# A change to a kernel

A Trainium2 kernel in Tile. Each change is traced through the code before it is run; then its result is given, and at the end why.

## The inputs

From the reference program:

~~~python
D_MODEL = 2048
BATCH = 1
SEQ = 512
DEPTH = 1
DEC_BATCH = 8
DEC_SEQ = 1
PAST_LEN = 4096
PAGE_SIZE = 128
MIX_WIDTH = D_MODEL
DN_WIDTH = MIX_WIDTH // 2
DN_HEADS = 8
DN_HEAD_DIM = DN_WIDTH // DN_HEADS
CONV_W = 4
CHUNK = 64
POOL_WIDTH = MIX_WIDTH - DN_WIDTH
POOL_WINDOWS = (2, 4, 8, 16)
N_POOL_GROUPS = len(POOL_WINDOWS)
POOL_GROUP = POOL_WIDTH // N_POOL_GROUPS
POOL_BUF = max(POOL_WINDOWS) - 1
D_FF = -(-8 * D_MODEL // (3 * 256)) * 256
IN_COLS = 4 * DN_WIDTH + 2 * DN_HEADS + POOL_WIDTH
EPS = 1e-6
kernel_name = "hymba_gdn_pool_decoder_step"
_drawn_inputs = setup_inputs
def setup_inputs(seed: int = 0) -> dict:
    key = jax.random.key(seed)
    ks = jax.random.split(key, 20)
    f32 = jnp.float32
    def nrm(k, shape, scale):
        return jax.random.normal(k, shape, f32) * scale
    x_prompt = nrm(ks[0], (BATCH, SEQ, D_MODEL), 1.0)
    x_sample = nrm(ks[1], (DEC_BATCH, DEC_SEQ, D_MODEL), 1.0)
    state_delta = nrm(ks[2], (DEPTH, DEC_BATCH, DN_HEADS, DN_HEAD_DIM, DN_HEAD_DIM), DN_HEAD_DIM ** -0.5)
    state_conv = nrm(ks[3], (DEPTH, DEC_BATCH, CONV_W - 1, 3 * DN_WIDTH), 1.0)
    state_pool = nrm(ks[4], (DEPTH, DEC_BATCH, POOL_BUF, POOL_WIDTH), 1.0)
    norm_mix = 1.0 + nrm(ks[5], (DEPTH, D_MODEL), 0.02)
    w_in = nrm(ks[6], (DEPTH, D_MODEL, IN_COLS), D_MODEL ** -0.5)
    conv_w = nrm(ks[7], (DEPTH, CONV_W, 3 * DN_WIDTH), CONV_W ** -0.5)
    a_log = jnp.log(jax.random.uniform(ks[8], (DEPTH, DN_HEADS), f32, 1.0, 16.0))
    dt = jnp.exp(jax.random.uniform(ks[9], (DEPTH, DN_HEADS), f32, math.log(1e-3), math.log(1e-1)))
    dt_bias = dt + jnp.log(-jnp.expm1(-dt))
    dn_norm = 1.0 + nrm(ks[10], (DEPTH, DN_HEAD_DIM), 0.02)
    w_pool = nrm(ks[11], (DEPTH, N_POOL_GROUPS, POOL_GROUP, POOL_GROUP), POOL_GROUP ** -0.5)
    pool_scale = 1.0 + nrm(ks[12], (DEPTH, POOL_WIDTH), 0.1)
    w_out = nrm(ks[13], (DEPTH, MIX_WIDTH, D_MODEL), (2 * DEPTH * MIX_WIDTH) ** -0.5)
    norm_ffn = 1.0 + nrm(ks[14], (DEPTH, D_MODEL), 0.02)
    w_gate_up = nrm(ks[15], (DEPTH, D_MODEL, 2 * D_FF), D_MODEL ** -0.5)
    w_down = nrm(ks[16], (DEPTH, D_FF, D_MODEL), (2 * DEPTH * D_FF) ** -0.5)
    norm_final = 1.0 + nrm(ks[17], (D_MODEL,), 0.02)
    return {"x_prompt": x_prompt, "x_sample": x_sample,
            "state_delta": state_delta, "state_conv": state_conv, "state_pool": state_pool,
            "norm_mix": norm_mix, "w_in": w_in, "conv_w": conv_w, "a_log": a_log,
            "dt_bias": dt_bias, "dn_norm": dn_norm, "w_pool": w_pool, "pool_scale": pool_scale,
            "w_out": w_out, "norm_ffn": norm_ffn, "w_gate_up": w_gate_up, "w_down": w_down,
            "norm_final": norm_final}
def setup_inputs(seed=0):
    import zlib
    import numpy as np
    out = dict(_drawn_inputs(seed))
    spreads = {}
    factors = {'dn_norm': 8.0, 'norm_ffn': 5.457, 'norm_final': 2.816}
    for name, (base, spread) in spreads.items():
        noise = np.random.default_rng([zlib.crc32(name.encode()), seed]).standard_normal(out[name].shape)
        drawn = base * np.exp(spread * noise) if base else spread * noise
        out[name] = __import__('jax').numpy.asarray(drawn.astype(out[name].dtype))
    for name, factor in factors.items():
        out[name] = (out[name] * factor).astype(out[name].dtype)
    return out
~~~

## The kernel

This version passes the check below. Parts that the changes do not touch are left out, as marked.

~~~python
from contextlib import ExitStack
import concourse.bass as bass
import concourse.tile as tile
from concourse import mybir
from concourse._compat import with_exitstack
from concourse.masks import make_identity
F32 = mybir.dt.float32
F32R = mybir.dt.float32r
I32 = mybir.dt.int32
AF = mybir.ActivationFunctionType
ALU = mybir.AluOpType
AX = mybir.AxisListType
PSUM = bass.MemoryType.PSUM
DRAM = bass.MemoryType.DRAM
P = 128
D = 2048
KT = D // P
NB = 8
SEQ = 512
NTOK = NB + SEQ
H = 8
NCH = 4
# ... lines 23 to 26 left out
CHUNKS = ((0, 264), (264, 520))
HALF = NTOK // 2
FP = FT // 2
SIZES = (7, 7, 8)
HG = 8
BUFS = {
    "ext": 2, "y": 1, "ys": 2, "g3": 3, "junk": 1, "ss": 2, "rr": 2, "nb": 1, "u": 1, "tm": 2, "xt_": 1, "uu": 2,
# ... lines 34 to 37 left out
class Weave:
    def __init__(self):
        self.tracks, self.wait, self.now = ([], []), [0, 0], 0
    def add(self, task, track=0, delay=0):
        self.tracks[track].append((task, self.now + delay))
    def step(self):
        self.now += 1
        for i, tasks in enumerate(self.tracks):
            self.wait[i] -= 1
            while tasks and self.wait[i] <= 0 and self.now >= tasks[0][1]:
                n = next(tasks[0][0], None)
                if n is None:
# ... lines 50 to 52 left out
    def finish(self, track):
        while self.tracks[track]:
            self.step()
@with_exitstack
def decoder_kernel(ctx, tc, x_prompt, x_sample, state_delta, state_conv, state_pool, norm_mix, w_in,
# ... lines 58 to 61 left out
    te, act, dve, pool, sp = nc.tensor, nc.scalar, nc.vector, nc.gpsimd, nc.sync
    const = ctx.enter_context(tc.tile_pool(name="const", bufs=1))
    dram = ctx.enter_context(tc.tile_pool(name="dram", bufs=1, space=DRAM))
    ps_mm = ctx.enter_context(tc.tile_pool(name="ps_mm", bufs=3, space=PSUM))
    ps_dn = ctx.enter_context(tc.tile_pool(name="ps_dn", bufs=5, space=PSUM))
    wpl = ctx.enter_context(tc.tile_pool(name="wpl", bufs=3))
    xs_ = ExitStack()
    xpl = xs_.enter_context(tc.tile_pool(name="xpl", bufs=1))
    mpl = ctx.enter_context(tc.tile_pool(name="mpl", bufs=1, side="right"))
    c1s = ExitStack()
    c1 = c1s.enter_context(tc.tile_pool(name="c1", bufs=1, side="right"))
    def pst():
        return ps_dn.tile([P, 512], F32, tag="dn", name="dn")
    ident = const.tile([P, P], F32, name="ident")
    make_identity(nc, ident)
    ones = const.tile([P, P], F32, name="ones")
    pool.memset(ones, 1.0)
    triu = c1.tile([P, P], F32, name="triu")
    pool.affine_select(out=triu, in_=ones, compare_op=ALU.is_ge, fill=0.0, base=0,
                       pattern=[[1, P]], channel_multiplier=-1)
    stril = c1.tile([P, P], F32, name="stril")
    pool.affine_select(out=stril, in_=ones, compare_op=ALU.is_gt, fill=0.0, base=0,
# ... lines 84 to 89 left out
    pool.affine_select(out=striu, in_=ones, compare_op=ALU.is_gt, fill=0.0, base=0,
# ... lines 91 to 93 left out
    for q in range(4):
        r = slice(32 * q, 32 * q + 32)
        pool.tensor_copy(i32[r, :], ident[r, r])
# ... lines 97 to 101 left out
    xh = xpl.tile([P, KT, NTOK], F32R, name="xh")
    xl = xpl.tile([P, KT, NTOK], F32R, name="xl")
    mixa = mpl.tile([P, 8, NTOK], F32, name="mixa")
    mixb = mpl.tile([P, 8, NTOK], F32, name="mixb")
    mix = [mixa[:, k, :] for k in range(8)] + [mixb[:, k, :] for k in range(8)]
    xhk = [xh[:, k, :] for k in range(KT)]
    xlk = [xl[:, k, :] for k in range(KT)]
    xs_d = dram.tile([KT, P, NTOK], F32, name="xs_d")
    h_d = dram.tile([KT, P, NTOK], F32, name="h_d")
    a_d = dram.tile([FP, P, 8, HALF], F32, name="a_d")
    weave = Weave()
    def granule(view, k0, n, mcols, parts=None):
# ... lines 114 to 119 left out
        def cut(eng, r=slice(0, f)):
            if eng is act:
# ... lines 122 to 124 left out
        if parts is None:
# ... lines 126 to 144 left out
    def accumulators():
        return [ps_mm.tile([P, c1 - c0], F32, tag="mm", name="mm") for c0, c1 in CHUNKS]
# ... lines 147 to 172 left out
    def part(hk, half, k0=0, k1=8):
        return (mixa, mixb)[hk][:, k0:k1, HALF * half:HALF * half + HALF]
    def subtract(dst, a, b, eng=dve):
        n = dst.shape[1]
        for r in (slice(0, n // 2), slice(n // 2, n)):
            eng.tensor_tensor(dst[:, r, :], a[:, r, :], b[:, r, :], op=ALU.subtract)
# ... lines 179 to 183 left out
    def pow_mhalf(out, src):
        n = src.shape[0]
        pool.tensor_tensor(out, src, mhalf[:n, :src.shape[1]], op=ALU.pow)
# ... lines 187 to 196 left out
    wba_raw = c1.tile([P, KT, 16], F32, name="wba_raw")
    wba = c1.tile([P, KT, 32], F32R, name="wba")
# ... lines 199 to 211 left out
    pre = pres.enter_context(tc.tile_pool(name="pre", bufs=1))
    ccs = pre.tile([P, NB, 24], F32, name="ccs")
    def columns():
        ext = pre.tile([P, 3 + SEQ], F32, tag="ext", name="ext", bufs=2)
# ... lines 216 to 223 left out
    with tc.tile_pool(name="ph0", bufs=2) as ph0, tc.high_priority(offset=10 * AHEAD), tc.manual_schedule():
        pr0 = ph0.tile([KT, P], F32, name="pr0", bufs=1)
        pr1 = ph0.tile([112, P], F32, name="pr1", bufs=1)
        pr2 = ph0.tile([32, P], F32, name="pr2", bufs=1)
        ss0 = ph0.tile([P, 10], F32, name="ss0", bufs=1)
        rs0 = ph0.tile([P, 8], F32, name="rs0", bufs=1)
        rb = ph0.tile([P, NTOK], F32, name="rb", bufs=1)
        sel = ph0.tile([P, NB], F32, name="sel", bufs=1)
        xts = [ph0.tile([P, D if ti else P], F32, name=f"xt{ti}", bufs=1) for ti in range(5)]
        def span(ti):
            return slice(NB + P * (ti - 1), NB + P * ti) if ti else slice(0, NB)
        def square_sums(ti, eng, cols=slice(0, D), j=0):
            src, out = xts[ti][:, cols], ss0[:, 2 * ti + j:2 * ti + j + 1]
            sq = ph0.tile([P, D // 2 if j else D], mybir.dt.bfloat16, name=f"sq{j}", bufs=1)[:, :src.shape[1]]
            if eng is act:
                act.activation(sq, src, AF.Square, accum_out=out)
            else:
                dve.scalar_tensor_tensor(sq, src, 1.0, src, op0=ALU.mult, op1=ALU.mult, accum_out=out)
        def roots(ti, parts=1):
# ... lines 243 to 246 left out
            pow_mhalf(r, s)
        def diagonal(ti):
            dg = ph0.tile([P, P], F32, name="dg")
            dve.tensor_scalar(dg, ident, rs0[:, ti:ti + 1], None, op0=ALU.mult)
            return dg
        def spread(dg):
            pb = pst()
            te.matmul(pb[:, :P], ones, dg, start=True, stop=True)
# ... lines 255 to 257 left out
        class Block:
# ... lines 259 to 264 left out
            def turn(self):
                self.pt = pt = pst()
                for kk in range(2):
                    for t in range(2):
                        c = 256 * kk + P * t
                        te.transpose(pt[:, c:c + P], xts[1 + 2 * self.ci + t][:, (self.k + kk) * P:(self.k + kk + 1) * P],
                                     ident)
            def fetch(self):
                act.copy(self.raw, self.pt.rearrange("p (k c) -> p k c", k=2))
            def norm(self, n=None):
                if not n:
                    self.xm = ph0.tile([P, 2, 256], F32, name="xm", bufs=4)
                c = slice(0, 256) if n is None else slice(P * n, P * n + P)
                r = slice(self.cols.start + c.start, self.cols.start + c.stop)
                for kk in range(2):
                    dve.scalar_tensor_tensor(self.xm[:, kk, c], self.pt[:, 256 * kk + c.start:256 * kk + c.stop],
                                             nmix(self.k + kk), rb[:, r], op0=ALU.mult, op1=ALU.mult)
# ... lines 282 to 288 left out
        w_first = weights(win_view(1024), KT, parts)
        w_second = weights(win_view(1024 + P), KT // 2, parts)
        raw3 = wpl.tile([P, HG * P], F32, tag="raw", name="raw")
        hi3, lo3 = (ph0.tile([P, HG * P], F32R, name=f"{x}3", bufs=1) for x in ("hi", "lo"))
# ... lines 293 to 309 left out
        sp.dma_start(adt[:, 0:H], a_log[0:1, :].broadcast_to([P, H]))
        sp.dma_start(adt[:, H:2 * H], dt_bias[0:1, :].broadcast_to([P, H]))
        pool.affine_select(out=sel, in_=ones[:, 0:NB], compare_op=ALU.is_ge, fill=0.0, base=0,
                           pattern=[[-KT, NB]], channel_multiplier=1)
        pool.affine_select(out=sel, in_=sel, compare_op=ALU.is_ge, fill=0.0, base=KT - 1,
                           pattern=[[KT, NB]], channel_multiplier=-1)
# ... lines 316 to 318 left out
        half = slice(0, D // 2), slice(D // 2, D)
# ... lines 320 to 322 left out
        def second(ci, j):
            if acc_second[ci] is None:
                acc_second[ci] = ps_mm.tile([P, CHUNKS[ci][1] - CHUNKS[ci][0]], F32, tag="mm", name="mm")
            for k in (2 * j, 2 * j + 1):
                step(acc_second, w_second, xhk, xlk, ci, k)
        def spill(kg):
            m, r = (mixa, mixb)[kg // 2], slice(4 * (kg % 2), 4 * (kg % 2) + 4)
            pool.dma_start(xs_d[4 * kg:4 * kg + 4].rearrange("k p c -> p k c"), m[:, r, :])
# ... lines 331 to 333 left out
        te.transpose(ptp[:, 0:KT], pr0, ident[:KT, :KT])
        pt0 = pst()
        te.transpose(pt0[:, 0:P], xts[0], ident)
        roots(1, 2)
        square_sums(0, act, slice(0, P))
        dve.tensor_copy(prm[:, 96:112], ptp[:, 0:KT])
        sb = ph0.tile([P, P], F32, name="sb", bufs=1)
        dve.tensor_scalar(sb, ones, ss0[:, 0:1], None, op0=ALU.mult)
        pb = pst()
        te.matmul(pb[:, :NB], sb, sel, start=True, stop=True)
        for h in range(2):
            act.copy((mixa, mixb)[h][:, :, 0:NB],
                     pt0[:, 0:P].rearrange("p (b k) -> p k b", k=KT)[:, 8 * h:8 * h + 8, :])
        dve.tensor_scalar(rb[:, 0:NB], pb[:, :NB], 1.0 / D, EPS, op0=ALU.mult, op1=ALU.add)
        pow_mhalf(rb[:, 0:NB], rb[:, 0:NB])
# ... lines 349 to 361 left out
        xms = ph0.tile([P, KT, NB], F32, name="xms", bufs=1)
        for h in range(2):
            r = slice(8 * h, 8 * h + 8)
            dve.tensor_tensor(xms[:, r, :], (mixa, mixb)[h][:, :, 0:NB],
                              prm[:, 96 + 8 * h:104 + 8 * h].rearrange("p (k o) -> p k o", o=1)
                              .broadcast_to([P, 8, NB]), op=ALU.mult)
        on_all(2, pb2)
        B[0].norm(1)
        dve.tensor_tensor(xms, xms, rb[:, 0:NB].rearrange("p (o b) -> p o b", o=1).broadcast_to([P, KT, NB]),
# ... lines 371 to 431 left out
        te.transpose(ptq[:, 0:112], pr1, ident[:112, :112])
# ... lines 433 to 435 left out
        te.transpose(ptq[:, 0:25], pr2[:25, :], ident[:25, :25])
# ... lines 437 to 441 left out
    with ExitStack() as p1:
        p1.enter_context(tc.manual_schedule(engines={mybir.EngineType.PE}))
        gt = p1.enter_context(tc.tile_pool(name="gt", bufs=1))
        d1 = p1.enter_context(tc.tile_pool(name="d1", bufs=1))
        def d1tile(tag, shape, name, dtype=F32):
            return (pre if tag == "ext" else d1).tile(shape, dtype, tag=tag, name=name, bufs=BUFS[tag])
        def scratch(*tags):
            width = {"nb": 1024, "u": 1024}
            tiles = [[d1tile(t, [P, width.get(t, SEQ)], "sc_" + t), 0] for t in tags]
            def take(n):
                for x in tiles:
# ... lines 453 to 463 left out
        def gates():
            take = scratch("aq", "g3")
            bas = d1tile("s0", [32, NTOK], "bas")
            for c0, c1 in CHUNKS:
                pa = pst()[:32, :c1 - c0]
                for k in range(KT):
                    te.matmul(pa, wba[:, k, :], xh[:, k, c0:c1], start=(k == 0), stop=False)
                    te.matmul(pa, wba[:, k, :], xl[:, k, c0:c1], start=False, stop=(k == KT - 1))
# ... lines 472 to 475 left out
            pt = pst()
            for c in range(NCH):
                te.transpose(pt[:, 32 * c:32 * c + 32], bas[:, NB + P * c:NB + P * (c + 1)], ident[:32, :32])
            pt2 = pst()
            te.transpose(pt2[:NB, 0:32], bas[:, 0:NB], ident[:32, :32])
            bt2 = take(160).rearrange("p (c j) -> p c j", c=5)
            dve.memset(bt2[:, 4, :], 0.0)
            dve.tensor_copy(bt2[:, 0:4, :], pt[:, 0:128].rearrange("p (c j) -> p c j", c=4))
# ... lines 484 to 498 left out
            dve.tensor_tensor(ax, bt[:, :, 8:16], db.rearrange("p (o h) -> p o h", o=1).broadcast_to([P, 5, H]),
# ... lines 500 to 513 left out
            dve.scalar_tensor_tensor(gtok, ax, -1.0, al.rearrange("p (o h) -> p o h", o=1).broadcast_to([P, 5, H]),
# ... lines 515 to 520 left out
            te.matmul(pg[:, 64:96], ones, g4, start=True, stop=True)
# ... lines 522 to 537 left out
            dve.tensor_tensor(ds_, es.rearrange("p a (h o) -> p (a h) o", o=1).broadcast_to([NB, 2 * H, NB]),
                              ident[:NB, :NB].rearrange("p (o b) -> p o b", o=1).broadcast_to([NB, 2 * H, NB]),
# ... lines 540 to 542 left out
            te.matmul(pe_[:, 0:128], ones[:NB, :], ds_.rearrange("p a b -> p (a b)"), start=True, stop=True)
# ... lines 544 to 568 left out
        def turned(dst, pieces):
            for r0, tiles in pieces:
                pt = pst()
                n = 0
                for t in tiles:
                    m = t.shape[0]
                    te.transpose(pt[:, n:n + m], t, ident[:m, :m])
                    n += m
                dve.tensor_copy(dst[:, r0:r0 + n], pt[:, :n])
                yield 1
        def states():
# ... lines 580 to 586 left out
            for i in range(3):
                wv = prm[:, i * 24:(i + 1) * 24].rearrange("p (t o) -> p t o", o=1).broadcast_to([P, 24, NB])
                sv = sct[:, :, i, :].rearrange("p b t -> p t b")
                if i == 0:
                    pool.tensor_tensor(scv, sv, wv, op=ALU.mult)
                else:
                    pool.tensor_tensor(tm, sv, wv, op=ALU.mult)
# ... lines 594 to 622 left out
        def bc3(a):
            return a.rearrange("p (c o) -> p c o", o=1).broadcast_to([P, NCH, P])
        def ck(c):
            return slice(P * c, P * (c + 1))
        def qkv_tile(sec, h, out, ext=None):
            t = sec * 8 + h
            if ext is None:
                ext = columns()
                product(weights(win_view(sec * 1024 + h * P), KT), xhk, xlk,
# ... lines 632 to 638 left out
        def decay(h):
            gcb = d1tile("g3", [P, SEQ], "gcb")
            sp.dma_start(gcb, gcr_d[h:h + 1, :].broadcast_to([P, SEQ]))
# ... lines 642 to 647 left out
        def squares(src, ss):
            junk = d1tile("junk", [P, P], "junk")
            for c in range(NCH):
                act.activation(junk, src[:, ck(c)], AF.Square, accum_out=ss[:, c:c + 1])
        def keys(h):
# ... lines 653 to 659 left out
            for c in range(NCH):
                te.transpose(ktp[:, ck(c)], kT[:, ck(c)], ident)
            ss = d1tile("ss", [P, NCH], "ss")
            squares(ktp, ss)
            dve.tensor_scalar(ss, ss, EPS, None, op0=ALU.add)
            rr = d1tile("rr", [P, NCH], "rr")
            pow_mhalf(rr, ss)
# ... lines 667 to 669 left out
            dve.tensor_tensor(ik, ss, rr, op=ALU.mult)
# ... lines 671 to 683 left out
        def eliminate(b):
# ... lines 685 to 691 left out
            for t in range(31, 0, -1):
# ... lines 693 to 695 left out
                dve.tensor_tensor(tv, nb[:, 0:t, t:t + 1].broadcast_to([64, t, w]),
                                  u[:, t:t + 1, t:32].broadcast_to([64, t, w]), op=ALU.mult)
# ... lines 698 to 703 left out
        def delta(h, qT, vT):
# ... lines 705 to 718 left out
            for c in range(NCH):
                te.transpose(qtp[:, ck(c)], qT[:, ck(c)], ident)
            ss = d1tile("ss", [P, NCH], "ss")
            squares(qtp, ss)
            dve.tensor_scalar(ss, ss, EPS, None, op0=ALU.add)
            fq = d1tile("fq", [P, NCH], "fq")
            pow_mhalf(fq, ss)
# ... lines 726 to 729 left out
            for it in range(3):
# ... lines 731 to 744 left out
                if it == 1:
                    vtp = pst()
                    for c in range(NCH):
                        te.transpose(vtp[:, ck(c)], vT[:, ck(c)], ident)
# ... lines 749 to 753 left out
            for c in range(NCH):
                if S is None:
# ... lines 756 to 772 left out
                if S is None:
# ... lines 774 to 777 left out
                te.matmul(op_[:, ck(c)], aq[:, ck(c)], W, start=(S is None), stop=True)
# ... lines 779 to 787 left out
            pow_mhalf(ro, so)
# ... lines 789 to 792 left out
        def gate(h, on):
            otp = pst()
            for c in range(NCH):
                te.transpose(otp[:, ck(c)], on[:, ck(c)], ident)
            yield 1
            dve.scalar_tensor_tensor(mix[h][:, NB:NTOK], otp, dnw, mix[h][:, NB:NTOK], op0=ALU.mult, op1=ALU.mult)
        smp = {}
        def sample_norms():
# ... lines 801 to 803 left out
            dve.tensor_tensor(ys, ccs.rearrange("p b t -> p t b"),
                              prm[:, 72:96].rearrange("p (t o) -> p t o", o=1).broadcast_to([P, 24, NB]), op=ALU.mult)
# ... lines 806 to 809 left out
            kk, qq = kqs[:, :, :, 0], kqs[:, :, :, 1]
            sq = take(192).rearrange("p (a h b) -> p a h b", a=3, h=H)
            pool.tensor_tensor(sq[:, 0], kk, kk, op=ALU.mult)
            pool.tensor_tensor(sq[:, 1], qq, qq, op=ALU.mult)
            pool.tensor_tensor(sq[:, 2], kk, qq, op=ALU.mult)
            yield 8
            pn = pst()
            te.matmul(pn[:, 0:192], ones, sq.rearrange("p a h b -> p (a h b)"), start=True, stop=True)
            nv = take(128)
            dve.tensor_scalar(nv, pn[:, 0:128], EPS, None, op0=ALU.add)
            kqd = take(HB)
            dve.tensor_copy(kqd, pn[:, 128:192])
# ... lines 822 to 824 left out
            dve.tensor_tensor(kns, kk, rn[:, 0:64].rearrange("p (h b) -> p h b", h=H), op=ALU.mult)
# ... lines 826 to 836 left out
        def sample_out():
# ... lines 838 to 856 left out
            te.matmul(po[:, 0:HB], ones, t1, start=True, stop=True)
# ... lines 858 to 864 left out
            te.transpose(pu[:HB, 0:P], us, ident)
# ... lines 866 to 869 left out
        def conv_out():
            for half in range(2):
                pt = pst()
                te.transpose(pt[:96, 0:P], ccs[:, 4 * half:4 * half + 4, :].rearrange("p b t -> p (b t)"), ident)
                st = d1tile("st", [P, P], "st")
                dve.tensor_copy(st[:96, :], pt[:96, 0:P])
# ... lines 876 to 879 left out
            pt = pst()
            te.transpose(pt[:72, 0:P], ccp.rearrange("p j t -> p (j t)"), ident)
            st = d1tile("st", [P, P], "st")
            dve.tensor_copy(st[:72, :], pt[:72, 0:P])
            sp.dma_start(nc_prompt[0, 0].rearrange("j (t p) -> (j t) p", p=P), st[:72, :])
        def z_tile(h):
            w = weights(win_view(3072 + h * P), KT)
            def evict(ci, c0, c1, acc):
                act.activation(mix[h][:, c0:c1], acc, AF.Silu)
            product(w, xhk, xlk, evict)
        wpv = w_pool[0].rearrange("g (k p) c -> p g k c", p=P)
        def pool_tile(t, operands):
            gi = t // 2
            win = 2 << gi
            w = weights(win_view(4112 + t * P), KT)
# ... lines 895 to 906 left out
            while d < win:
# ... lines 908 to 913 left out
            pw = d1tile("s2", [P, NTOK], "pw")
            dve.scalar_tensor_tensor(pw[:, NB:NTOK], cur[:, 15:527], 1.0 / win, pe0[:, 15:527],
# ... lines 916 to 921 left out
        def pool_mix(gi, dh, dl):
            hi, lo = granule(wpv[:, gi], 0, 2, 256)
            yield 1
            for mo in range(2):
                w = [(hi[:, k, mo * P:(mo + 1) * P], lo[:, k, mo * P:(mo + 1) * P]) for k in range(2)]
                m = 8 + 2 * gi + mo
                for ci, (c0, c1) in enumerate(CHUNKS):
# ... lines 929 to 931 left out
                    with tc.high_priority(offset=AHEAD):
                        act.activation(mix[m][:, c0:c1], acc[ci], AF.Copy, scale=pscale(m - 8))
                    yield 1
        def pool_out():
            pt = pst()
            te.transpose(pt[:64, 0:P], pcs.rearrange("p b t -> p (b t)"), ident)
            st = d1tile("st", [P, P], "st")
            dve.tensor_copy(st[:64, :], pt[:64, 0:P])
# ... lines 940 to 942 left out
            pt = pst()
            te.transpose(pt[:120, 0:P], pcp.rearrange("p j t -> p (j t)"), ident)
            st = d1tile("st", [P, P], "st")
            dve.tensor_copy(st[:120, :], pt[:120, 0:P])
# ... lines 947 to 977 left out
        def operands(t):
            gi = t // 2
            if gi not in splits:
                tags = ("ext", "ext") if gi == 3 else (("aq", "vs"), ("qts", "xt_"))[gi % 2]
                dh = [d1tile(x, [P, NTOK], "dh", F32R) for x in tags]
                dl = [d1tile("kd", [P, NTOK], "dl", F32R) for _ in range(2)]
# ... lines 984 to 992 left out
        for k in order[:14]:
            split(xhk[k], xlk[k], mix[k])
        w = weights(w_out[0].rearrange("(k p) c -> p k c", p=P)[:, :, 8 * P:9 * P], KT)
        acc_out = [ps_mm.tile([P, HALF], F32, tag="mm", name="mm") for _ in range(3)]
        def step_out(i, half):
            k = order[i]
            (wh, wl), c = w[k], slice(HALF * half, HALF * half + HALF)
            acc = acc_out[2 if half else k // 8]
            start, stop = i == 0 or not half and i == 8, i == KT - 1 or not half and i == 7
# ... lines 1002 to 1004 left out
        for i in range(KT + SKEW):
            if i == 14:
                weave.finish(1)
                for k in order[14:]:
                    split(xhk[k], xlk[k], mix[k])
            if i < KT:
# ... lines 1011 to 1018 left out
    def stacked(name, bufs=1, side="left"):
        stack = ExitStack()
        return stack, stack.enter_context(tc.tile_pool(name=name, bufs=bufs, side=side, reuse_waits="tile"))
    f12s, f12 = stacked("f12", side="right")
    def form_tiles(pool_, name):
        return tuple(pool_.tile([P, 8, HALF], F32R, name=name + x) for x in "hl")
# ... lines 1025 to 1028 left out
    sqa = p2a.tile([P, NTOK], F32, name="sqa")
    rb2 = p2a.tile([P, NTOK], F32, name="rb2")
    p2s, p2 = stacked("p2", side="right")
    cm = p2.tile([P, 3, HALF], F32, name="cmo")
    wov = w_out[0].rearrange("(k p) c -> p k c", p=P)
    forms = {"B11": (xh[:, 0:8, 0:HALF], xl[:, 0:8, 0:HALF]), "B21": (xh[:, 8:16, 0:HALF], xl[:, 8:16, 0:HALF]),
             "B22": (xh[:, 8:16, HALF:], xl[:, 8:16, HALF:]), "T1": (xh[:, 0:8, HALF:], xl[:, 0:8, HALF:]),
             "T2": b11, "T3": b21, "T4": form_tiles(t4p, "t4o")}
    wgv = w_gate_up[0].rearrange("(k p) c -> p k c", p=P)
    FORM = {"M1": ("A11", "B11"), "M2": ("A12", "B21"), "M3": ("S4", "B22"), "M4": ("A22", "T4"),
            "M5": ("S1", "T1"), "M6": ("S2", "T2"), "M7": ("S3", "T3")}
    FIRST = ("M1", "M2", "M4", "M7", "M6", "M5", "M3")
    LASTLY = ("M1", "M7", "M6", "M5", "M3", "M2", "M4")
    STEADY = ("M1", "M4", "M7", "M6", "M5", "M2", "M3")
    fb = mixb.rearrange("p k c -> p (k c)")
    quarters = mixa[:, 0:4, :].rearrange("p k c -> p (k c)").rearrange("p (q c) -> p q c", q=8)
    rows = [mix[m] for m in (4, 5, 10, 11, 12, 13, 14, 15)]
    def load_raw(src, t=None):
        if t is None:
# ... lines 1048 to 1064 left out
    class Pair:
        def __init__(self, view, out):
            self.view, self.out, self.raw, self.w, self.bank, self.between = view, out, {}, {}, {}, {}
# ... lines 1068 to 1077 left out
        def multiply(self, n):
            self.bank[n] = self.take()
            w, form = FORM[n]
            k0 = 0
            for k, task in self.between.get(n, ()):
                if k > k0:
                    passes(self.bank[n], self.w[w], form, stop=False, ks=range(k0, k))
                task()
                k0 = k
            passes(self.bank[n], self.w[w], form, ks=range(k0, self.w[w][0].shape[1]))
        def take(self):
            return pst()[:, :HALF]
        def combine(self, n):
            m1, u2, u3 = (cm[:, q, :] for q in range(3))
            b = self.bank
            if n == "M1":
                act.copy(m1, b[n])
            elif n == "M6":
                dve.tensor_tensor(u2, m1, b[n], op=ALU.add)
                dve.tensor_tensor(u3, u2, b["M7"], op=ALU.add)
                self.out(1, 0, u3, b["M4"])
# ... lines 1099 to 1101 left out
            elif n == "M2":
# ... lines 1103 to 1105 left out
        def plain(self, hook):
            w = self.w
            a, (b0, *c) = [pst()[:, :HALF] for _ in range(2)], [pst()[:, :HALF] for _ in range(3)]
# ... lines 1109 to 1120 left out
            passes(c[0], w["A12"], "B22", start=False)
            b1 = pst()[:, :HALF]
            passes(b1, w["A22"], "B21")
            hook(3)
            self.out(0, 1, cm[:, 0, :], c[0])
            self.out(1, 0, cm[:, 1, :], b1)
            passes(c[1], w["A22"], "B22", start=False)
            hook(4)
            self.out(1, 1, cm[:, 1, :], c[1])
    class LastPair(Pair):
        def __init__(self, view, to, done):
            super().__init__(view, None)
            self.to, self.done = to, done
        def take(self):
            return ps_mm.tile([P, HALF], F32, tag="mm", name="mm")
        def add(self, name):
            r = self.raw
            a, b, dst, op = {"S3": ("A11", "A21", "A21", ALU.subtract), "S2": ("A22", "S3", "S3", ALU.subtract),
                             "S1": ("S2", "A11", "A11", ALU.add), "S4": ("A12", "S2", "S2", ALU.subtract)}[name]
            r[name] = r[dst]
            dve.tensor_tensor(r[name], r[a], r[b], op=op)
        def combine(self, n):
            m1, u2, u3 = (cm[:, q, :] for q in range(3))
            p = self.bank[n]
            def add(x, a, b=None):
                dve.tensor_tensor(x, a, x if b is None else b, op=ALU.add)
            if n == "M1":
                act.copy(m1, p)
                add(self.to(0, 0), m1)
            elif n == "M7":
                add(u3, p, m1)
            elif n == "M6":
                add(u3, p)
                add(u2, p, m1)
                add(self.to(1, 1), u3)
                add(self.to(1, 0), u3)
            elif n == "M5":
                add(self.to(1, 1), p)
# ... lines 1159 to 1164 stand in the diff
            elif n == "M2":
                add(self.to(0, 0), p)
                self.done(0, 0)
            elif n == "M4":
                add(self.to(1, 0), p)
                self.done(1, 0)
    def strassen(pairs, r21, hook, extra, order=FIRST):
        steps = [(q, n) for q in range(len(pairs)) for n in (order if q == len(pairs) - 1 else STEADY)]
        def block(i):
            return (pairs[steps[i][0]], FORM[steps[i][1]][0]) if i < len(steps) else (None, "")
        for i, (q, n) in enumerate(steps):
            j = i % 7
            hook(q, j)
            if q + 1 < len(pairs):
                swap = q + 2 == len(pairs) and order is FIRST
                name = {0: "A21", 2: "A11", 3: "A12" if swap else "A22", 4: "A22" if swap else "A12"}.get(j)
                if name:
                    pairs[q + 1].load(name, r21 if name == "A21" else None)
            (p, name), (p4, name4) = block(i + 3), block(i + 4)
            pool_ = extra if i % 4 == 0 else wpl
            lastly = isinstance(p4 or p, LastPair)
            if name4 in ("S1", "S2", "S3") and not lastly:
                p4.add(name4)
            if name and (name != "S4" or lastly):
                p.cut(name, pool_)
            if name4 == "S4" or name4[:1] == "S" and lastly:
                p4.add(name4)
            pairs[q].multiply(n)
            pairs[q].combine(n)
            if name == "S4" and not lastly:
                p.cut(name, pool_)
    def gate_out(i, half, a, b):
        c = slice(HALF * half, HALF * half + HALF)
        dve.tensor_tensor(sg[:, i, c], a, b, op=ALU.add)
        act.activation(sg[:, i, c], sg[:, i, c], AF.Silu)
    def up_out(i, half, a, b):
        dve.tensor_tensor(quarters[:, 4 + 2 * i + half, :], a, b, op=ALU.add)
# ... lines 1202 to 1214 left out
    def sample_state(i):
# ... lines 1216 to 1221 left out
        pool.dma_start(ub.rearrange("p b v -> p (b v)"),
                       u_d[r0:r0 + 4, :].rearrange("(o b) v -> o (b v)", o=1).broadcast_to([P, 4 * P]))
        yield
        kv = kns[:, h, bs].rearrange("p (b o) -> p b o", o=1).broadcast_to([P, 4, P])
        eg = sgb[:, 0, h, bs].rearrange("p (b o) -> p b o", o=1).broadcast_to([P, 4, P])
# ... lines 1227 to 1232 left out
    def roots(half):
        pn = pst()
        for j, t0 in enumerate((0, P, HALF - P)):
            te.matmul(pn[:, 2 * j:2 * j + 2], sqa[:, HALF * half + t0:HALF * half + t0 + P], ones[:, 0:2],
                      start=True, stop=True)
        sv = p2a.tile([P, 3], F32, tag="sv", name="sv")
        rv = p2a.tile([P, 3], F32, tag="rv", name="rv")
        dve.tensor_scalar(sv, pn[:, 0:6].rearrange("p (j o) -> p j o", o=2)[:, :, 0], 1.0 / D, EPS,
                          op0=ALU.mult, op1=ALU.add)
        pow_mhalf(rv, sv)
        return rv
    def diagonals(rv):
        dg = p2a.tile([P, HALF], F32, tag="dg", name="dg", bufs=1)
        for j, (t0, n) in enumerate(((0, P), (P, P), (2 * P, HALF - 2 * P))):
            dve.tensor_scalar(dg[:, t0:t0 + n], ident[:, P - n:P], rv[:, j:j + 1], None, op0=ALU.mult)
        return dg
    def spread(half, dg):
        pb = pst()[:, :HALF]
        te.matmul(pb, ones, dg, start=True, stop=True)
        act.copy(rb2[:, HALF * half:HALF * half + HALF], pb)
# ... lines 1253 to 1256 left out
    def normed(hk, half, k0, k1, eng=dve):
        x, rb = part(hk, half, k0, k1), rb2[:, HALF * half:HALF * half + HALF]
        eng.tensor_tensor(x, x, rb.rearrange("p (o c) -> p o c", o=1).broadcast_to([P, k1 - k0, HALF]), op=ALU.mult)
    def mix_t1(k0, k1, eng=dve):
        x = part(0, 0, k0, k1)
        eng.tensor_tensor(x, part(0, 1, k0, k1), x, op=ALU.subtract)
# ... lines 1263 to 1270 left out
    def out_pair(m0):
        def out(i, half, a, b):
            x = mix[m0 + i][:, HALF * half:HALF * half + HALF]
# ... lines 1274 to 1278 left out
    def squares_out(now=False):
        while ready and (now or ready[0][1] + 1 < clock[0]):
            m, _ = ready.pop(0)
            sq = p2.tile([P, NTOK], F32, tag="sq", name="sq")
            act.activation(sq, mix[m], AF.Square)
            pool.dma_start(h_d[m], mix[m])
            (dve if now else pool).tensor_tensor(sqa, sqa, sq, op=ALU.add)
            weigh.append((m, clock[0] + 3))
        while weigh and (now or weigh[0][1] <= clock[0]):
            m, _ = weigh.pop(0)
            act.activation(mix[m], mix[m], AF.Copy, scale=nffn(m))
    PAIRS = (10, 12, 0, 2, 4, 6)
    ops = [out_pair(m) for m in PAIRS]
    last = out_pair(KT - 2)
    r21o = fb[:, 6 * NTOK:6 * NTOK + HG * P]
    xr = p2.tile([P, NTOK], F32, name="xr")
# ... lines 1295 to 1304 left out
    pool.dma_start(mix[9], xs_d[9])
    acc9 = [pst()[:, :HALF] for _ in range(3)]
    def add9(*parts):
        for x, c in parts:
            dve.tensor_tensor(mix[9][:, halves[c]], mix[9][:, halves[c]], acc9[x], op=ALU.add)
# ... lines 1310 to 1313 left out
    for m in (10, 11):
        pool.dma_start(mix[m], xs_d[m])
    ops[0].cut("A22")
    ops[0].add("S3")
    halves = slice(0, HALF), slice(HALF, NTOK)
    for c in halves:
        dve.tensor_tensor(xr[:, c], xr[:, c], acc_out[0], op=ALU.add)
    for half, c in enumerate(halves):
        dve.tensor_tensor(mix[8][:, c], xr[:, c], acc_out[1 + half], op=ALU.add)
    act.activation(sqa, mix[8], AF.Square)
    pool.dma_start(h_d[8], mix[8])
# ... lines 1325 to 1335 left out
    def between(q, j):
        clock[0] += 1
        squares_out()
        if j == 0 and q + 1 < len(ops):
            for m in (PAIRS[q + 1], PAIRS[q + 1] + 1):
                pool.dma_start(mix[m], xs_d[m])
        if q == len(ops) - 1:
            for x in {0: ("+A21",), 2: ("+A11",), 3: ("+A12",), 4: ("+A22",), 5: ("A11",), 6: ("A21",)}.get(j, ()):
                if x[0] == "+":
                    last.load(x[1:], r21o if x == "+A21" else None)
                else:
                    last.cut(x)
            if j == 5:
                gu[0].load("A11")
    strassen(ops, r21o, between, sc0, STEADY)
    for m in (KT - 2, KT - 1):
        pool.dma_start(mix[m], xs_d[m])
    acc_a, acc_b, acc_c = ([pst()[:, :HALF] for _ in range(2)] for _ in range(3))
    w = last.w
    def place(pair, name, hold):
        hi, lo = (hold.rearrange("p k c -> p (k c)")[:, j * HG * P:(j + 1) * HG * P] for j in range(2))
        raw = pair.raw[name]
        act.copy(hi, raw)
        dve.tensor_tensor(lo, raw, hi.bitcast(F32), op=ALU.subtract)
        pair.w[name] = [x.rearrange("p (k c) -> p k c", c=P) for x in (hi, lo)]
# ... lines 1361 to 1377 left out
    def add_to(i, half, acc):
        x = mix[KT - 2 + i][:, HALF * half:HALF * half + HALF]
        dve.tensor_tensor(x, x, acc, op=ALU.add)
    def finish(i, half, acc):
        c = slice(HALF * half, HALF * half + HALF)
        add_to(i, half, acc)
        sq = p2.tile([P, NTOK], F32, tag="sq", name="sq")[:, c]
        act.activation(sq, mix[KT - 2 + i][:, c], AF.Square)
        act.dma_start(h_d[KT - 2 + i][:, c], mix[KT - 2 + i][:, c])
        return sq, c
    def total(sq, c):
        dve.tensor_tensor(sqa[:, c], sqa[:, c], sq, op=ALU.add)
    last.cut("A12")
    gu[0].load("A21")
    passes(acc_a[0], w["A11"], "B11")
    last.cut("A22", sc0)
# ... lines 1394 to 1397 left out
        for half in range(2):
# ... lines 1399 to 1409 left out
    rv = roots(0)
    passes(acc_c[0], w["A11"], "T1", stop=False, ks=range(6, 8))
    passes(acc_c[1], w["A21"], "T1", stop=False, ks=range(5))
    spread(0, diagonals(rv))
# ... lines 1414 to 1429 left out
    cm = cmp_.tile([P, 3, HALF], F32, name="cm")
    sg = cmp_.tile([P, 2, NTOK], F32, name="sg")
# ... lines 1432 to 1436 left out
    def two():
        return [pst()[:, :HALF] for _ in range(2)]
    c0 = [ps_mm.tile([P, HALF], F32, tag="mm", name="mm") for _ in range(2)]
    a0 = two()
    halves = slice(0, HALF), slice(HALF, NTOK)
    w0, w1 = gu[0].w, gu[1].w
    passes(a0[0], w0["A11"], "B11")
    rv = roots(1)
# ... lines 1445 to 1447 left out
    dg = diagonals(rv)
# ... lines 1449 to 1477 left out
    c1 = [ps_mm.tile([P, HALF], F32, tag="mm", name="mm"), pst()[:, :HALF]]
# ... lines 1479 to 1499 left out
    t4h = fl.tile([P, 8, HALF], F32R, name="T4h")
    flls, fll = stacked("fll", side="right")
    forms["T4"] = (t4h, fll.tile([P, 8, HALF], F32R, name="T4l"))
# ... lines 1503 to 1508 left out
    up_out(0, 1, cm[:, 0, :], c1[0])
    gu[2].cut("S3")
    gu[2].add("S2")
    up_out(1, 0, cm[:, 1, :], h1[1])
    up_out(1, 1, cm[:, 1, :], c1[1])
    QUARTER = ("B11", "B12", "B21", "B22", "T1", "T2", "T3", "T4")
    wdq = w_down[0].rearrange("(q j p) c -> p q j c", j=2, p=P)
    stage, spare, staged = [], [], {}
    def fetch(name, part_):
        n = SIZES[part_]
        staged[name] = []
        for r in range(0, n, 2):
            k = min(2, n - r)
            if part_ == 0:
                st = rows[len(spare) % len(rows)]
                spare.append(name)
            else:
                st = stage[-1][1].tile([P, NTOK], F32, tag="st", name="st", bufs=7)
            st = st.rearrange("p (k c) -> p k c", k=2)[:, 0:k, :]
            fp = sum(SIZES[:part_]) + r
            pool.dma_start(st, a_d[fp:fp + k, :, QUARTER.index(name), :].rearrange("k p c -> p k c"))
            staged[name].append((r, st))
    def fill(name, part_):
        if name not in staged:
            fetch(name, part_)
        hi, lo = forms[name]
        for r, st in staged.pop(name):
            k = st.shape[1]
            act.copy(hi[:, r:r + k, :], st)
            dve.tensor_tensor(lo[:, r:r + k, :], st, hi[:, r:r + k, :].bitcast(F32), op=ALU.subtract)
    adding = []
    def squares(now=False):
        if ready and (now or ready[0][3] < clock[0]):
            m, c0, c1, _ = ready.pop(0)
            x = mix[m][:, c0:c1]
            first = m == 2 * ORDER[0]
            sq = sq2 if first else wdp.tile([P, NTOK], F32, tag="sq", name="sq")
            act.activation(sq[:, c0:c1], x, AF.Square)
# ... lines 1547 to 1554 stand in the diff
        q0, q1 = sum(SIZES[:part_]), sum(SIZES[:part_ + 1])
        def view(i, j):
            return wdq[:, q0:q1, j, (2 * mp + i) * P:(2 * mp + i + 1) * P]
        def to(i, half):
            return mix[2 * mp + i][:, HALF * half:HALF * half + HALF]
        def out(i, half, a, b):
            x = to(i, half)
            dve.tensor_tensor(x, x, a, op=ALU.add)
            dve.tensor_tensor(x, x, b, op=ALU.add)
# ... lines 1564 to 1575 stand in the diff
    ORDER = (3, 2, 5, 6, 7, 4, 0, 1)
    dps = [[down_pair(part_, mp) for mp in ORDER] for part_ in range(len(SIZES))]
    r21s = fb[:, 0:HG * P], sg.rearrange("p i c -> p (i c)")[:, 0:HG * P]
    TAIL = {0: ("+A21",), 2: ("+A11",), 3: ("+A12",), 4: ("+A22",), 5: ("A11",), 6: ("A21",)}
    LAST = {0: ("+A11", "+A21", "+A12", "T3"), 1: ("+A22", "B11"), 2: ("A11",), 3: ("T1", "A21"), 4: ("A12", "B21", "<B22")}
    HEAD = {0: ("B22", "+A11", "+A22", "+A21"), 1: ("+A12",), 2: ("A11", "S3", "T2"), 3: ("A22",), 4: ("-S3", "S2")}
    def turn(events, p, r21, part_=0):
        for x in events:
            if x[0] == "+":
                p.load(x[1:], r21 if x == "+A21" else None)
            elif x[0] in "A-":
                p.cut(x.strip("-"))
            elif x[0] == "S":
                p.add(x)
            elif x[0] == "<":
                fetch(x[1:], part_)
            else:
                fill(x, part_)
    def run(pairs, r21, hook=None, order=FIRST, last=None):
        if stage:
            stage.pop()[0].close()
        def during(q, j):
            if hook:
                hook(q, j)
            if last and q == len(pairs) - 1:
                turn(TAIL.get(j, ()), last, r21)
        xcs, xcp = stacked("xc")
        strassen(pairs, r21, during, xcp, order)
        xcs.close()
        stage.append(stacked("st"))
    def cross(part_, last, done=None, then=None):
        r21, r21_ = r21s if part_ == 0 else r21s[1:] * 2
        last.cut("A12")
        fill("T4", part_)
        last.plain(lambda step: turn(LAST[step], dps[part_][0], r21, part_))
        if done:
            done()
        dps[part_][0].plain(lambda step: turn(HEAD[step], dps[part_][1], r21_, part_))
        if then:
            then()
    def hidden(q, j):
        if j == 1 and q % 2 == 0:
            gated(q // 2)
            to_dram(q // 2)
        if q % 2 == 1 and j in (0, 3) and q < 32:
            next(states[q // 2])
# ... lines 1622 to 1668 stand in the diff
    states = [sample_state(i) for i in range(16)]
    run(gu[2:-1], r21s[0], hidden, STEADY, gu[-1])
    sss.close()
    for m in (6, 7):
        pool.dma_start(mix[m], h_d[m])
    cross(0, gu[-1], lambda: gated(FP - 1), lambda: to_dram(FP - 1))
    for mp in ORDER[1:]:
        for m in (2 * mp, 2 * mp + 1):
            pool.dma_start(mix[m], h_d[m])
    for part_ in range(1, len(SIZES)):
        run(dps[part_ - 1][1:-1], r21s[1], None, STEADY, dps[part_ - 1][-1])
        cross(part_, dps[part_ - 1][-1])
# ... lines 1681 to 1698 stand in the diff
    cms.close()
    for x in (wds, flls, f12s):
        x.close()
_INS = ['x_prompt', 'x_sample', 'state_delta', 'state_conv', 'state_pool', 'norm_mix', 'w_in', 'conv_w',
        'a_log', 'dt_bias', 'dn_norm', 'w_pool', 'pool_scale', 'w_out', 'norm_ffn', 'w_gate_up', 'w_down',
        'norm_final']
_OUTS = [((1, 512, 2048), 'float32'), ((8, 1, 2048), 'float32'), ((1, 1, 8, 128, 128), 'float32'),
         ((1, 1, 3, 3072), 'float32'), ((1, 1, 15, 1024), 'float32'), ((1, 8, 8, 128, 128), 'float32'),
         ((1, 8, 3, 3072), 'float32'), ((1, 8, 15, 1024), 'float32')]
def kernel(**inputs):
    import numpy as _np
    import concourse.bacc as _bacc
    import concourse.tile as _tile
    from concourse import mybir as _mybir
    from concourse.bass_utils import run_bass_kernel_spmd as _run
    nc = _bacc.Bacc("TRN2", target_bir_lowering=False, num_devices=1)
    arrays, args = {}, []
    for name in _INS:
        a = _np.ascontiguousarray(inputs[name])
        arrays[f"in_{name}_dram"] = a
        args.append(nc.dram_tensor(f"in_{name}_dram", a.shape, _mybir.dt.from_np(a.dtype), kind="ExternalInput").ap())
    for i, (shape, dtype) in enumerate(_OUTS):
        dt = _mybir.dt.from_np(_np.dtype(dtype))
        args.append(nc.dram_tensor(f"out_{i}_dram", shape, dt, kind="ExternalOutput").ap())
    with _tile.TileContext(nc) as tc:
        decoder_kernel(tc, *args)
    r = _run(nc, [arrays], core_ids=[0])
    return tuple(r.results[0][f"out_{i}_dram"] for i in range(len(_OUTS)))
~~~

## The check

Each version is built for the chip and then run in the instruction-level simulator with its race detector on. The run must end, and the outputs must be finite and agree with the reference within bounds. A version can fail by a data race, a semaphore race, a deadlock, NaN or inf, wrong values, a read of memory that it has not written, or a refusal by the build. The simulator fills memory that was never written with NaN and refuses most reads of bytes that still belong to an earlier tile. Tile gives a tile its slot at its first write; tiles of one tag take their slots in the order in which the code first writes them, while other ready work may be reordered; a deadlock over slots is found when the kernel is built.

## Change 1, to the kernel above

~~~diff
--- before.py
+++ after.py
@@ -1159,6 +1159,7 @@
                 self.done(1, 1)
                 add(u2, p)
                 add(self.to(0, 1), u2)
+                self.done(None, 1)
             elif n == "M3":
                 add(self.to(0, 1), p)
                 self.done(0, 1)
@@ -1547,8 +1548,10 @@
             act.activation(x, x, AF.Copy, scale=nfin(m))
             if not first:
                 adding.append((sq[:, c0:c1], sq2[:, c0:c1]))
-    def add_up(eng=dve):
-        while adding:
+    late = {}
+    def add_up(eng=dve, n=9):
+        while adding and n:
+            n -= 1
             sq, total = adding.pop(0)
             eng.tensor_tensor(total, total, sq, op=ALU.add)
     def down_pair(part_, mp):
@@ -1564,12 +1567,20 @@
             if half and part_ == len(SIZES) - 1:
                 ready.append((2 * mp + i, 0, NTOK, clock[0]))
         def done(i, half):
+            if i is None:
+                add_up(n=1)
+                return
             m, c = 2 * mp + i, slice(HALF * half, HALF * half + HALF)
-            add_up()
-            sq = wdp.tile([P, NTOK], F32, tag="sq", name="sq")[:, c]
+            last = half in late
+            sq = sql[:, c] if last else wdp.tile([P, HALF], F32, tag="sqh", name="sqh")
             act.activation(sq, mix[m][:, c], AF.Square)
             act.activation(mix[m][:, c], mix[m][:, c], AF.Copy, scale=nfin(m))
-            dve.tensor_tensor(sq2[:, c], sq2[:, c], sq, op=ALU.add)
+            if last:
+                if half:
+                    add_up()
+                dve.tensor_tensor(sq2[:, c], sq2[:, c], late[half], op=ALU.add)
+            else:
+                late[half] = sq
         if part_ == len(SIZES) - 1 and mp == ORDER[-1]:
             return LastPair(view, to, done)
         return Pair(view, out)
@@ -1622,47 +1633,63 @@
     rv, fins, smps = {}, [], {}
     def tile_(t):
         return slice(NB + P * t, NB + P * t + P)
-    def token_roots(tiles, samples=False):
+    def token_roots(tiles):
         pn = pst()
-        n = len(tiles) + samples
         for j, t in enumerate(tiles):
-            te.matmul(pn[:, 2 * j:2 * j + 2], sq2[:, tile_(t)], ones[:, 0:2], start=True, stop=True)
-        if samples:
-            ss = smps["ss"] = wdp.tile([P, P], F32, tag="sq", name="sqs")
-            dve.tensor_copy(ss.rearrange("p (b k) -> p b k", b=NB),
-                            sq2[:, 0:NB].rearrange("p (b o) -> p b o", o=1).broadcast_to([P, NB, KT]))
-            te.matmul(pn[:, 2 * n - 2:2 * n], ss, ones[:, 0:2], start=True, stop=True)
-        sv = wdp.tile([P, 3], F32, tag="sv", name="sv", bufs=2)
-        rs = wdp.tile([P, 3], F32, tag="rv", name="rv", bufs=2)
+            c = tile_(t)
+            te.matmul(pn[:, 2 * j:2 * j + 2], sq2[:, c], ones[:, 0:2], start=True, stop=False)
+            te.matmul(pn[:, 2 * j:2 * j + 2], sql[:, c], ones[:, 0:2], start=False, stop=True)
+        finish_roots(pn, tiles)
+    def finish_roots(pn, tiles):
+        n = len(tiles)
+        sv = wdp.tile([P, 2], F32, tag="sv", name="sv", bufs=3)
+        rs = wdp.tile([P, 2], F32, tag="rv", name="rv", bufs=3)
         dve.tensor_scalar(sv[:, :n], pn[:, 0:2 * n].rearrange("p (j o) -> p j o", o=2)[:, :, 0], 1.0 / D, EPS,
                           op0=ALU.mult, op1=ALU.add)
-        for j in range(n):
-            pow_mhalf(rs[:, j:j + 1], sv[:, j:j + 1])
-            rv[tiles[j] if j < len(tiles) else "s"] = rs[:, j:j + 1]
-    def tokens(t, pairs=((2, 3), (1, 0))):
-        for pair in pairs:
+        pow_mhalf(rs[:, :n], sv[:, :n])
+        for j, t in enumerate(tiles):
+            rv[t] = rs[:, j:j + 1]
+    def sample_roots():
+        s8 = wdp.tile([P, NB], F32, name="s8")
+        dve.tensor_tensor(s8, sq2[:, 0:NB], sql[:, 0:NB], op=ALU.add)
+        ss = wdp.tile([P, P], F32, name="sqs")
+        dve.tensor_copy(ss.rearrange("p (b k) -> p b k", b=NB),
+                        s8.rearrange("p (b o) -> p b o", o=1).broadcast_to([P, NB, KT]))
+        pn = pst()
+        te.matmul(pn[:, 0:2], ss, ones[:, 0:2], start=True, stop=True)
+        finish_roots(pn, ("s",))
+    turned_ = {}
+    def turn_tokens(t, kgs, bank=None):
+        for kg in kgs:
+            pt = turned_[t, kg] = (bank or pst)()
+            for kk in range(4):
+                te.transpose(pt[:, kk * P:(kk + 1) * P], mix[4 * kg + kk][:, tile_(t)], ident)
+    def out_tokens(t):
+        for pair in ((2, 3), (1, 0)):
             ot = (fins[0][1] if fins else wpl).tile([P, HG * P], F32, tag="ot" if fins else "raw", name="ot")
             for kg in pair:
-                pt = pst()
-                for kk in range(4):
-                    te.transpose(pt[:, kk * P:(kk + 1) * P], mix[4 * kg + kk][:, tile_(t)], ident)
-                o = ot[:, 512 * (kg % 2):512 * (kg % 2) + 512]
+                o, pt = ot[:, 512 * (kg % 2):512 * (kg % 2) + 512], turned_[t, kg]
                 if kg % 2 == 0:
                     act.activation(o, pt, AF.Copy, scale=rv[t])
                 else:
                     dve.tensor_scalar(o, pt, rv[t], None, op0=ALU.mult)
             sp.dma_start(y_prompt[0][P * t:P * t + P, 512 * min(pair):512 * (max(pair) + 1)], ot)
+    def wide_bank():
+        return ps_mm.tile([P, 512], F32, tag="mm", name="mm")
     def sample_rows():
         xs = fins[0][1].tile([P, P], F32, name="xs", bufs=1)
         for m in range(2):
             dve.tensor_copy(xs.rearrange("p (b k) -> p k b", b=NB)[:, 8 * m:8 * m + 8, :], (mixa, mixb)[m][:, :, 0:NB])
+        return xs
+    def sample_out_rows(xs):
         pt = pst()
         te.transpose(pt[:, 0:P], xs, ident)
         o = fins[0][1].tile([P, P], F32, name="os", bufs=1)
         dve.tensor_scalar(o, pt[:, 0:P], rv["s"], None, op0=ALU.mult)
         sp.dma_start(y_sample.rearrange("b s (k p) -> (b s k) p", p=P), o)
     def sums(q, j):
-        add_up(pool if q < 6 else dve)
+        if q < len(dps[-1]) - 2 or j < 2:
+            add_up(pool)
         squares()
         clock[0] += 1
     sss, ssp = stacked("ss", 2, "right")
@@ -1681,18 +1708,27 @@
     stage.pop()[0].close()
     wds, wdp = stacked("wd", side="right")
     sq2 = wdp.tile([P, NTOK], F32, name="sq2")
+    sql = wdp.tile([P, NTOK], F32, name="sql")
     lastp = dps[-1][-1]
-    lastp.between["M4"] = [(0, lambda: token_roots((2, 3))), (4, lambda: tokens(2))]
+    lastp.between["M2"] = [(4, lambda: turn_tokens(2, (2, 3, 1)))]
+    lastp.between["M4"] = [(1, lambda: token_roots((2, 3))), (5, lambda: turn_tokens(2, (0,))), (6, lambda: out_tokens(2))]
     run(dps[-1][1:], r21s[1], sums, LASTLY)
     stage.pop()[0].close()
     for x in ("T4", "T3", "T2"):
         fls[x].close()
     fins.append(stacked("fin", 6))
-    tokens(3)
-    token_roots((0, 1), True)
-    tokens(0)
-    sample_rows()
-    tokens(1)
+    turn_tokens(3, (2, 3, 1))
+    token_roots((0, 1))
+    turn_tokens(3, (0,))
+    out_tokens(3)
+    sample_roots()
+    turn_tokens(0, (2, 3, 1), wide_bank)
+    turn_tokens(0, (0,))
+    xs = sample_rows()
+    turn_tokens(1, (2, 3, 1, 0))
+    out_tokens(0)
+    sample_out_rows(xs)
+    out_tokens(1)
     fins[0][0].close()
     for x in ("T1", "B22"):
         fls[x].close()
~~~

### Trace

1. The diff, hunk by hunk.
 - `LastPair.combine`, M5: adds `self.done(None, 1)` after the add into `to(0, 1)`.
 - `add_up`: gains a limit `n=9`; a dict `late` is new.
 - `done`: new tag `sqh` [P, 260] in `wdp`, the tile `sql`, and entries of `late`.
 - `token_roots`, `finish_roots`, `sample_roots`: sums are split over `sq2` and `sql`; `sv`/`rv` become [P, 2] with 3 buffers; `s8` and `sqs` are new.
 - `turn_tokens`, `out_tokens`, `wide_bank`: transposes part from evacuation; three banks come from `ps_mm`.
 - `sums`: `add_up(pool)` only where `q < 6 or j < 2`.
 - Tail: `sql` is allocated, M2 and M4 get `between` tasks, and the closing calls are reordered.

2. M5 hunk, together with `sums`. Is a row's square ever left out of the total? `run(dps[-1][1:], ...)` has 7 pairs, q = 0 to 6, and `len(dps[-1]) - 2` is 6. A STEADY pair finishes a row's second half at two steps at most, while each hook squares one row. Take the last row of q=5, finished at j=6 with stamp T. At q=6, j=0 the test `ready[0][3] < clock[0]` is T < T and fails; the clock becomes T+1. At j=1 `add_up(pool)` runs first and empties the older entry, then `squares` puts one entry in `adding`. From j=2 on no hook adds.

3. LASTLY is M1, M7, M6, M5, M3, M2, M4, so M5 is j=3. There `done(None, 1)` runs `add_up(n=1)`, which takes that one entry. M3's `add_up()` under `if half` would take any remainder before tokens 2 and 3 are summed. The count closes at zero left.

4. Tag `sq` in `wdp` has one buffer. Can a new `sq` wait for an add coded after it? Each hook calls `add_up` before `squares`, and `squares` pops one entry. After q=6, j=1 no `sq` is made. The order holds.

5. `done`, by hand.
 - M5 calls `done(1, 1)`: 1 is not in `late`, so `sqh` gets the square of mix[3], columns 260:520.
 - M3 calls `done(0, 1)`: `sql[:, 260:520]` gets the square of mix[2], then `sq2[:, c]` += `late[1]`.
 - M2 calls `done(0, 0)`: a second `sqh` gets the square of mix[2], columns 0:260.
 - M4 calls `done(1, 0)`: `sql[:, 0:260]` gets the square of mix[3], and `sq2` += `late[0]`.

 Every square lands in exactly one of `sq2` and `sql`. The second `sqh` needs the first's slot, whose last reader is M3's add, coded earlier. Each Square precedes the in-place `nfin` scaling. The operands are all [P, 260] in SBUF. The first square that `squares` takes, m = 6, writes `sq2` over all 520 columns, so no accumulation reads unwritten bytes.

6. Is mix[3], half 1, still changed after its square? `to(1, 1)` is added in M6 and M5 only, before `done(1, 1)`. `to(0, 1)` ends in M3, `to(0, 0)` in M2 and `to(1, 0)` in M4, each just before its `done`.

7. `token_roots((2, 3))` runs in M4 after k=0. `tile_(2)` is 264:392 and `tile_(3)` is 392:520, both inside half 1, so M3 has written `sql` there. The later call for (0, 1) reads 8:136 and 136:264; the last four columns cross into half 1. It stands after `run`, when both halves of `sql` are written.

8. Accumulation in `pn`: columns 0:2 get a starting matmul, then one with `start=False, stop=True`; then columns 2:4 do the same. By the Trainium skill's PSUM page a starting matmul clears the written bits over the whole bank but not the data. The first group is complete by the time the second clears them, and the two groups are never open together. The `stop=False`/`start=False` pair names the same columns, so the second matmul adds. Values are right.

9. M4's own group is open meanwhile, in a `ps_mm` bank; the transposes and `pn` go to `ps_dn` banks. Pieces of M4 are k 0:1, 1:5, 5:6, 6:8, because SIZES[2] is 8; of M2, 0:4 and 4:8. Each k is covered once. The body of `passes` is left out, but `multiply` prints that only the last piece uses the default `stop`, and a printed call with `ks=range(6, 8)` shows that a continuation piece is a form it takes.

10. Are the transposed rows final? M2's task takes groups 2, 3 and 1, rows 4 to 15. ORDER puts rows 0 and 1 at q=5 and rows 2 and 3 at q=6, so rows 4 to 15 end before; the last scaling of any of the older rows is at q=6, j=1, and M2 is j=5. Group 0 is turned in M4 after k=4: rows 2 and 3, half 1, were scaled in M3 and M5.

11. PSUM slots. `ps_dn` has 5. Tokens 2 take three banks, `pn` one, group 0 one: five. `out_tokens(2)` reads its four after `finish_roots` has read `pn`, all coded before `turn_tokens(3, ...)`. Token 3 repeats 3 + 1 + 1 and is evacuated by `out_tokens(3)`.

12. Then `sample_roots` takes one, token 0 group 0 one, and token 1 four: six tiles for five slots. The sixth can use the slot of the sample `pn`, whose reader `finish_roots` is coded earlier. `sample_out_rows` needs one more; `out_tokens(0)` comes first and releases token 0's group 0. Could `out_tokens(0)` itself wait on token 1? It needs `rv[0]` and its four banks only. No cycle.

13. `wide_bank` takes three of `ps_mm`'s three slots, [P, 512] F32, 2048 bytes, one bank. The earlier holders M3, M2 and M4 are read by their `combine`, inside `run`. Nothing later takes from `mm`. Token 0's three banks are read by `out_tokens(0)`.

14. `rv` lifetimes: three `finish_roots` calls, three buffers in `rv` and in `sv`, so no scale is overwritten. `pow_mhalf` on width 2 reads `mhalf[:128, :2]`; a printed call already uses width 8. Pool operands are in SBUF. Keys 2, 3, 0, 1 and "s" are all set before use.

15. `ot`: two `raw` tiles for token 2 before `fins` exists, then six tiles of `fin` with 6 buffers for tokens 3, 0 and 1. The samples: `s8` adds columns 0:8 of both sums, `sqs` spreads to (b k) = 128 columns, and the row order equals that of `xs`.

16. Space: `wdp` gains `sql` 2080, `sqh` 1040, `sqs` 512 and `s8` 32 bytes, and a few bytes in `sv`/`rv`, some 3.7 KB. The full total needs pools and tiles in the lines left out (the forms, constants, `cmp_`), so it cannot be formed. The forms, mix rows and weight buffers are large, hence this stays the open risk.

17. Forecast: the riskiest access is `token_roots((2, 3))` inside M4, reading `sql` and `sq2` while the last pair is unfinished; it is closed by `late[half]` and `add_up()` in M3's `done`. The tightest slots, the five `dn` banks, close by program order. With no fault in the printed lines, a pass is expected; a refusal for space ranks next.

Verdict before the run: it passes the check (chance of passing: 80 in 100).

### Result

The version passed the check. It also gave the right result on a Trainium2 chip.

## Why change 1 passed

A near version deadlocked:

~~~text
DeadlockException: Deadlock detected!
Tile sq_25232 (needed by I-25233, InstActivation from kernel.py::1547) is waiting for a slot of tag 'sq' (without tag= or offset=, a tile's tag is its name) of pool 'wd' (bufs=1); all of that tag's slots are held by sq_25165.
If the tiles on a line above must be live at the same time, raise bufs= for their tag or give some of them another tag.
  line 1759, in kernel: with _tile.TileContext(nc) as tc:
~~~

From that version to this one:

~~~diff
--- before.py
+++ after.py
@@ -1689,5 +1689,5 @@
         sp.dma_start(y_sample.rearrange("b s (k p) -> (b s k) p", p=P), o)
     def sums(q, j):
-        if q < len(dps[-1]) - 2:
+        if q < len(dps[-1]) - 2 or j < 2:
             add_up(pool)
         squares()
~~~

The place that could break most easily is the handover of `sq`, which has one buffer in `wdp`. `squares` writes a new `sq`, and the previous one is released only after the add that `add_up` pops from `adding`.

Near the end of q=5, a row completed at j=4 is squared in the hook of j=6 (the `out` calls for j=4 and j=6 are in left-out lines, so this timing is likely). The row completed at j=6 gets stamp T; at q=6, j=0 the test `ready[0][3] < clock[0]` is T < T, and at j=1 it passes.

With `if q < len(dps[-1]) - 2 or j < 2`, j=0 at q=6 still calls `add_up(pool)`, so the older `sq` is read and freed before j=1 asks for its successor.

Without `or j < 2`, q=6 adds nothing until `self.done(None, 1)` in M5, j=3. The Square at j=1 then needs a slot whose last reader is coded later. The message matches: an `InstActivation` needs `sq_25232` while `sq_25165` holds the only slot of tag `sq` in pool `wd`. That these are the rows squared at j=1 and j=6 is likely; the message names tiles, an instruction and its line, not rows.

The deciding rule, first writes of a tag in code order with a slot freed by its readers, holds up the later add where `tc.manual_schedule()` fixes each engine's order, as it does here; its first part comes from the check's statement. The kernel before the change called `add_up` at every hook.

The trace in hindsight. The forecast was right. Step 4 decided it, asking whether a new `sq` can wait for an add coded after it.

Step 2 is false in "At j=1 `add_up(pool)` runs first and empties the older entry": that entry, made at q=5, j=6, is emptied at q=6, j=0, and at j=1 `adding` is already empty.

Step 4 is false in "Each hook calls `add_up` before `squares`": the hooks at q=6, j=2 to 6, five of them, do not; its next words, that no `sq` is made after j=1, keep the conclusion.

Step 1 is false in calling `sqs` new: the removed lines already made a tile named `sqs`, under `tag="sq"`; what is new is that it has a tag and a slot of its own.

Step 2's claim on STEADY timing and step 9's use of `passes` rested partly on left-out lines. The build settles the space doubt of step 16 and the slot counts of steps 11 to 13.

To carry over. When a change stops or delays the call that consumes a single-buffered tile, run the stamps and queue over the boundary trips and check that each old tile's last reader is coded before the next tile's first write.
